# A change to a kernel

A Trainium2 kernel in raw Bass. Each change is traced through the code before it is run; then its result is given, and at the end why.

## The inputs

From the reference program:

~~~python
D_MODEL = 1024
BATCH = 1
SEQ = 256
DEPTH = 2
N_EVEN = (DEPTH + 1) // 2
N_ODD = DEPTH // 2
EPS = 1e-6
GM_GROUPS = 4
GM_CH = D_MODEL // 8
GM_WIDTH = GM_GROUPS * GM_CH
GM_CHUNK = 128
POOL_WINDOWS = (2, 4, 8, 16)
POOL_GROUPS = len(POOL_WINDOWS)
POOL_CH = D_MODEL // 8
POOL_WIDTH = POOL_GROUPS * POOL_CH
POOL_MAXW = max(POOL_WINDOWS)
EVEN_IN = 2 * GM_WIDTH + POOL_WIDTH
EVEN_MIX = GM_WIDTH + POOL_WIDTH
DA_HEADS = D_MODEL // 128
DA_QK_DIM = 64
DA_V_DIM = 2 * DA_QK_DIM
DA_Q_WIDTH = DA_HEADS * 2 * DA_QK_DIM
DA_V_WIDTH = DA_HEADS * DA_V_DIM
ODD_IN = 2 * DA_Q_WIDTH + DA_V_WIDTH
Q_BLOCK = 128
ROPE_THETA = 10000.0
PEER_HEADS = 8
PEER_NKEYS = 128
PEER_EXPERTS = PEER_NKEYS * PEER_NKEYS
PEER_QDIM = 256
PEER_HALF = PEER_QDIM // 2
PEER_TOPK = 16
PEER_TOKEN_BLOCK = 128
DEPTH_2 = 1
N_MEM = 256
D_MIX = D_MODEL
HEAD_DIM = 64
RET_WIDTH = D_MIX // 2
RWKV_WIDTH = D_MIX - RET_WIDTH
RET_HEADS = RET_WIDTH // HEAD_DIM
RWKV_HEADS = RWKV_WIDTH // HEAD_DIM
def setup_inputs(seed=0):
    out = dict(first_inputs(seed))
    for name, value in second_inputs(seed + 1).items():
        if name != "x":
            out[name + "_2"] = value
    return out
def setup_inputs(seed=0):
    import zlib
    import numpy as np
    out = dict(_drawn_inputs(seed))
    spreads = {}
    factors = {'norm_mix': 3.981,
     'norm_ffn': 3.41,
     'ev_g_v': 8.0,
     'ev_b_s': 7.454,
     'ev_pool_scale': 6.049,
     'od_lam_q1': 8.0,
     'od_g_sub': 7.06,
     'ret_gn_w_2': 2.876,
     'ret_gn_b_2': 7.042,
     'rwkv_w_up_2': 8.0,
     'rwkv_a0_2': 3.865,
     'rwkv_a_up_2': 3.745,
     'rwkv_k_k_2': 3.352,
     'rwkv_k_a_2': 2.755,
     'rwkv_gn_w_2': 3.26,
     'rwkv_gn_b_2': 7.379,
     'norm_xattn_2': 8.0,
     'norm_mem_2': 7.089,
     'norm_mlp_2': 5.928}
    for name, (base, spread) in spreads.items():
        noise = np.random.default_rng([zlib.crc32(name.encode()), seed]).standard_normal(out[name].shape)
        drawn = base * np.exp(spread * noise) if base else spread * noise
        out[name] = __import__('jax').numpy.asarray(drawn.astype(out[name].dtype))
    for name, factor in factors.items():
        out[name] = (out[name] * factor).astype(out[name].dtype)
    return out
~~~

## The kernel

This version passes the check below. Parts that the changes do not touch are left out, as marked.

~~~python
import math
import numpy as np
import concourse.bass as bass
from concourse import mybir
F32 = mybir.dt.float32
F32R = mybir.dt.float32r
I32 = mybir.dt.int32
U32 = mybir.dt.uint32
ALU = mybir.AluOpType
ACT = mybir.ActivationFunctionType
AX_X = mybir.AxisListType.X
P = 128
D = 1024
KB = D // P
T = 256
TT = T // P
BANK = 512
RING = 4
HEADS, TOPK, KEYS = 8, 16, 128
CHUNK = 64
# ... lines 21 to 27 left out
def shape_constants():
# ... lines 29 to 40 left out
    parts = [
        ("ident", eye), ("ones", np.ones((P, P))), ("half_ones", same_half), ("rot", rot),
        ("iota", np.tile(p, (P, 1))), ("iota16", np.tile(np.arange(16), (P, 1))),
# ... lines 44 to 48 left out
    at = 0
# ... lines 50 to 73 left out
    before = (s < t) & chunk_same
# ... lines 75 to 85 left out
        self.sem = nc.alloc_semaphore(name)
        self.base = 0
    def at(self, n):
        return n + self.base
    def close(self, raised):
        self.base += raised
# ... lines 92 to 100 left out
        self.tiles, self.count, self.first = tiles, count, first
def view(t, at, n, w):
    return t[:, at:at + n * w].rearrange("p (n w) -> p n w", w=w)
# ... lines 104 to 106 left out
        self.at = sb("pick_at", [P, TT, 2, TOPK], U32)
# ... lines 108 to 118 left out
class Core:
    def __init__(self, nc, dram):
        self.nc, self.dram = nc, dram
        sb = lambda name, shape, dt=F32: nc.alloc_sbuf_tensor(name, shape, dt)
        aligned = lambda: (nc.sbuf_base + 31) // 32 * 32
        def over(name, shape, dt, start):
            return nc.alloc_sbuf_tensor_at(name, shape, dt, offset=start)
        arena_at = aligned()
        self.arena = sb("arena", [P, P * T])
# ... lines 128 to 130 left out
        self.h_low = sb("h_low", [P, KB, T], F32R)
        self.scratch = over("scratch", [P, 2 * KB * T], F32, h_at)
        self.act_high = over("act_high", [P, RING, T], F32R, h_at)
        self.act_low = over("act_low", [P, RING, T], F32R, h_at + RING * T * 4)
        self.hidden_high = over("hidden_high", [P, 32, T], F32R, arena_at + 4 * 10240)
        self.hidden_low = over("hidden_low", [P, 32, T], F32R, arena_at + 4 * 18432)
# ... lines 137 to 146 stand in the diff
        self.gain = sb("gain", [P, 4, KB])
        self.trig = sb("trig", [P, 4, T])
        self.pick = Picks(sb)
        self.bank = [nc.alloc_psum_tensor(f"bank{i}", [P, BANK], F32) for i in range(8)]
        self.flags = {}
        self.segments = []
        self.next_segment = 0
    def sig(self, name):
        if name not in self.flags:
            self.flags[name] = Signal(self.nc, name)
        return self.flags[name]
    def c(self, name):
        a, b = CONST[name]
        return self.const[:, a:b]
    def col(self, name, n=None):
        a, b = COLS[name]
        return self.cols[:, a:b] if n is None else self.cols[:, a + n:a + n + 1]
    def add_segment(self, name):
        tiles = self.dram[name]
        first = self.segments[-1].first + self.segments[-1].count if self.segments else 0
        self.segments.append(Segment(tiles, tiles.shape[0], first))
    def load_tile(self, sp, seg, n, slot):
        sp.wait_ge(self.sig("tiles_used").sem, n + (seg.first + 1))
        sp.dma_start(self.raw[:, slot, :], seg.tiles[n]).then_inc(self.sig(f"slot{slot}_loaded").sem, 16)
# ... lines 171 to 174 left out
    def stream(self, sp, seg, k):
# ... lines 176 to 180 left out
    def take_segment(self):
        k = self.next_segment
        self.next_segment += 1
        return self.segments[k], k
    def make_high(self, act, seg, n, slot):
        act.wait_ge(self.sig(f"slot{slot}_loaded").sem, n * (16 // RING) + 16 * (seg.first // RING + 1))
        self.nc.scalar.activation(self.high[:, slot, :], self.raw[:, slot, :], ACT.Identity) \
            .then_inc(self.sig("high_ready").sem, 1)
    def make_low(self, eng, seg, n, slot):
        eng.wait_ge(self.sig("high_ready").sem, n + (seg.first + slot + 1))
        eng.tensor_tensor(self.low[:, slot, :], self.raw[:, slot, :], self.high[:, slot, :].bitcast(F32), ALU.subtract) \
            .then_inc(self.sig(f"low{slot}_ready").sem, 1)
    def wait_turn(self, pe, seg, turn, slot):
        pe.wait_ge(self.sig(f"low{slot}_ready").sem, turn + (seg.first // RING + 1))
    def paced(self, eng, seg, per_turn, ahead, make, finish, every=1):
        turns = seg.count // per_turn
        for n in range(ahead):
            make(0, n)
        def turn(i, last):
# ... lines 200 to 208 left out
    def norm(self, src, gain, shift, scaled, dst=None):
        nc, sig = self.nc, self.sig
        squared, summed, rooted, step = (sig(n) for n in ("squared", "square_sums", "rooted", "dve_step"))
# ... lines 212 to 214 left out
        with nc.Block() as block:
# ... lines 216 to 237 left out
            def _(pe):
# ... lines 239 to 241 left out
                    mm = nc.tensor.matmul(sums, self.c("ones"), scaled[:, k, :], start=(k == 0), stop=(k == KB - 1))
                mm.then_inc(summed.sem, 1)
# ... lines 244 to 262 left out
    def split(self, src, high, low):
        nc, rounded = self.nc, self.sig("norm_rounded")
        pairs = src.shape[1] // 2
        with nc.Block() as block:
            @block.scalar
            def _(act):
                for n in range(pairs):
                    nc.scalar.activation(high[:, 2 * n:2 * n + 2, :], src[:, 2 * n:2 * n + 2, :], ACT.Identity).then_inc(rounded.sem, 1)
# ... lines 271 to 277 left out
    def product(self, out, slot, rhs, k, start, stop):
        high, low = self.high[:, slot, k * P:(k + 1) * P], self.low[:, slot, k * P:(k + 1) * P]
        skip = not (start or stop)
        mm = None
# ... lines 282 to 284 left out
    def linear(self, engine, take, groups=1, rhs=None):
        nc, sig = self.nc, self.sig
        free, used = sig("bank_free"), sig("tiles_used")
        rhs_high, rhs_low = rhs or (self.h_high, self.h_low)
        seg, k = self.take_segment()
        blocks = seg.count // groups
        per_turn = RING * groups
        with nc.Block() as block:
            @block.sync
            def _(sp):
                self.stream(sp, seg, k)
            @block.tensor
            def _(pe):
                with pe.Fori(0, blocks // RING) as turn:
                    for b in range(RING):
                        pe.wait_ge(free.sem, turn * RING + free.at(b + 1 - RING))
                        for g in range(groups):
                            slot = (b * groups + g) % RING
                            pe.wait_ge(sig(f"low{slot}_ready").sem,
# ... lines 304 to 308 left out
            def take_out(eng):
                def finish(i, t):
                    b = t // groups
                    eng.wait_ge(used.sem, i * per_turn + (seg.first + RING + t + 1))
                    take(i * RING + b, self.bank[b][:, 0:T]).then_inc(free.sem, 1)
                return finish
            def make_high(act):
                return lambda i, t: self.make_high(act, seg, i * per_turn + (t - t % RING), t % RING)
            def make_low(eng, slots):
                def make(i, t):
                    if t % RING in slots:
                        self.make_low(eng, seg, i * per_turn + (t - t % RING), t % RING)
                return make
            nothing = lambda i, t: None
            @block.scalar
            def _(act):
                self.paced(act, seg, per_turn, RING - 1, make_high(act), take_out(act) if engine == "scalar" else nothing, groups)
            @block.vector
            def _(dve):
                self.paced(dve, seg, per_turn, RING - 1, make_low(dve, (0, 2)), take_out(dve) if engine == "vector" else nothing, groups)
            @block.gpsimd
            def _(pool):
                self.paced(pool, seg, per_turn, RING - 1, make_low(pool, (1, 3)), nothing)
# ... lines 332 to 334 left out
    def add_to_x(self, gate=None):
# ... lines 336 to 341 left out
    def load(self, eng, pairs):
        loaded = self.sig("small_loaded")
        for dst, name in pairs:
            eng.dma_start(dst, self.dram[name]).then_inc(loaded.sem, 16)
        eng.wait_ge(loaded.sem, loaded.at(16 * len(pairs)))
        return 16 * len(pairs)
def setup(core):
    nc, sig = core.nc, core.sig
    loaded, step, sined = sig("small_loaded"), sig("dve_step"), sig("angles_ready")
    pos = core.scratch[:, 0:2 * T].bitcast(I32)
    pos_f = view(core.scratch, 2 * T, 2, T)
    turns = core.scratch[:, 4 * T:5 * T]
    angle = view(core.scratch, 5 * T, 4, T)
    n = [0]
    with nc.Block() as block:
        @block.sync
        def _(sp):
            core.first_tiles(sp, 0)
        @block.scalar
        def _(act):
            n[0] = core.load(act, [(core.const[:], "resident"), (core.cols[:], "cols"), (pos, "positions")] +
                             [(core.x[:], "x")])
            nc.scalar.activation(core.gain[:, 0, :], core.col("c"), ACT.Silu)
            act.wait_ge(sined.sem, sined.at(1))
            nc.scalar.activation(core.trig[:], angle, ACT.Sin)
        @block.vector
# ... lines 368 to 375 stand in the diff
            link(nc.vector.tensor_copy(pos_f, pos.rearrange("p (n t) -> p n t", n=2)))
            for which, freq in enumerate(("inv_freq_a", "inv_freq_b")):
                for quarter in range(2):
                    out = angle[:, 2 * which + quarter, :]
                    link(nc.vector.tensor_scalar(out, pos_f[:, which, :], core.c(freq), None, ALU.mult))
                    link(nc.vector.tensor_scalar(turns, out, 1.0 / (2 * math.pi), 0.25 * quarter, ALU.mult, ALU.add))
                    link(nc.vector.tensor_scalar(turns, turns, ROUND, None, ALU.add))
                    link(nc.vector.tensor_scalar(turns, turns, ROUND, None, ALU.subtract))
                    high = 6.28125
                    mid = float(np.float32(np.round((2 * math.pi - high) * 2 ** 20) / 2 ** 20))
                    low = 2 * math.pi - high - mid
# ... lines 387 to 389 left out
                    if quarter:
                        link(nc.vector.tensor_scalar(out, out, math.pi / 2, None, ALU.add))
                    link(nc.vector.tensor_scalar(out, out, 3.1415925, -3.1415925, ALU.min, ALU.max))
            nc.vector.memset(core.scratch[:, 11 * T:11 * T + 1], 0.0).then_inc(sined.sem, 1)
            step.used = link.n
    step.close(step.used)
# ... lines 396 to 473 stand in the diff
        if n % 4 == 3 or n == len(src) - 1:
            mm.then_inc(raised.sem, 1)
def token_major(core, jobs):
    nc, sig = core.nc, core.sig
    turned, kept = sig("turned"), sig("turned_kept")
    groups = []
    for src, dst in jobs:
        blocks = src.shape[1]
# ... lines 482 to 484 left out
    with nc.Block() as block:
        @block.tensor
        def _(pe):
            for n, (src, dst, t, b) in enumerate(groups):
                if n >= 4:
                    pe.wait_ge(kept.sem, kept.at(n - 3))
                transposes(core, pe, [src[:, b + i, t * P:(t + 1) * P] for i in range(4)], [core.bank[n % 4]], turned)
        @block.scalar
        def _(act):
            for n, (src, dst, t, b) in enumerate(groups):
                act.wait_ge(turned.sem, turned.at(n + 1))
                nc.scalar.activation(dst[:, t, b * P:(b + 4) * P], core.bank[n % 4][:], ACT.Identity).then_inc(kept.sem, 1)
    turned.close(len(groups))
    kept.close(len(groups))
def even_mixer(core):
    nc, sig, A = core.nc, core.sig, core.arena
# ... lines 501 to 505 left out
    spatial, bias = view(A, 8192, 4, P), view(A, 8704, 4, P)
# ... lines 507 to 509 left out
    step, loaded = sig("dve_step"), sig("small_loaded")
# ... lines 511 to 515 left out
    with nc.Block() as block:
        @block.sync
        def _(sp):
            n[0] = core.load(sp, [(spatial, "ev_w_s"), (bias, "ev_b_s"), (inv_count, "inv_count"),
                                    (w_pool, "ev_w_pool"), (mask, "even_mask")])
# ... lines 521 to 524 left out
                mm = nc.tensor.matmul(mean, core.c("ones"), v[:, g, :], start=(g == 0), stop=(g == 3))
# ... lines 526 to 528 left out
                mm = nc.tensor.matmul(var, core.c("ones"), squares[:, g, :], start=(g == 0), stop=(g == 3))
            mm.then_inc(vars_.sem, 1)
        @block.scalar
        def _(act):
            nc.scalar.activation(v, v, ACT.Gelu).then_inc(gelus.sem, 1)
            nc.scalar.activation(u, u, ACT.Gelu)
            act.wait_ge(vars_.sem, vars_.at(1))
            nc.scalar.activation(root, var, ACT.Sqrt, bias=core.c("eps"), scale=1.0 / 512).then_inc(rooted.sem, 1)
# ... lines 537 to 589 left out
        def _(act):
            for g in range(4):
                act.wait_ge(pools.sem, pools.at(g + 1))
                nc.scalar.activation(cat[:, 4 + g, :], core.bank[4 + g][:, 0:T], ACT.Identity, scale=core.col("ev_pool_scale", g))
# ... lines 594 to 603 left out
    nc, sig, A = core.nc, core.sig, core.arena
    queries, keys = view(A, 0, 16, T), view(A, 4096, 16, KEYS)
    core.linear("scalar", core.copy_to(queries))
    scored, kept, loaded = sig("keys_scored"), sig("key_scores_kept"), sig("small_loaded")
# ... lines 608 to 610 left out
        def _(sp):
            n[0] = core.load(sp, [(A[:, 4096:4096 + 16 * KEYS], f"peer_keys{layer}")])
# ... lines 613 to 625 left out
        def _(act):
            for g in range(TT * 4):
                act.wait_ge(scored.sem, scored.at(g + 1))
                nc.scalar.activation(core.arena[:, SCORES_AT + g * BANK:SCORES_AT + (g + 1) * BANK], core.bank[g % 4][:], ACT.Identity) \
                    .then_inc(kept.sem, 1)
# ... lines 631 to 633 left out
def peer_scores(core, layer):
    nc, sig = core.nc, core.sig
    used, free, step, picked = sig("tiles_used"), sig("bank_free"), sig("dve_step"), sig("experts_picked")
    seg, k = core.take_segment()
    acts = view(core.arena, 0, P, T)
# ... lines 639 to 642 left out
    with nc.Block() as block:
        @block.sync
        def _(sp):
            core.stream(sp, seg, k)
# ... lines 647 to 657 left out
        def _(pool):
            core.paced(pool, seg, RING, RING - 1, lambda i, t: core.make_low(pool, seg, i * RING + (t - t % RING), t % RING),
                       lambda i, t: None)
        @block.scalar
        def _(act):
            def high(i, t):
# ... lines 664 to 680 left out
        def _(dve):
            link = Chain(step, dve)
            for h in range(HEADS):
# ... lines 684 to 720 left out
                iota = core.c("iota16").unsqueeze(1).to_broadcast([P, 16, 16])
# ... lines 722 to 738 left out
def peer_gates(core, layer):
    nc, sig, b = core.nc, core.sig, core.pick
    exped, gated, turned, step = sig("gates_exped"), sig("gates_ready"), sig("turned"), sig("dve_step")
    gates = b.expo[:].rearrange("p t h k -> p (t h) k")
    total = b.total[:]
    with nc.Block() as block:
        @block.scalar
        def _(act):
            nc.scalar.activation(b.expo[:], b.expo[:], ACT.Exp).then_inc(exped.sem, 1)
        @block.vector
        def _(dve):
# ... lines 750 to 756 left out
            for n in range(3):
                dve.wait_ge(turned.sem, turned.at(n + 1))
                nc.vector.tensor_copy(b.by_pick[:, n, :], core.bank[n][:, 0:T])
        @block.tensor
        def _(pe):
            for n in range(3):
# ... lines 763 to 765 left out
                else:
                    src = [b.chosen[:, n, t, :] for t in range(TT)]
                transposes(core, pe, src, [core.bank[n]], turned)
    step.close(step.used)
    turned.close(3)
    exped.close(1)
# ... lines 772 to 812 stand in the diff
    seg, k = core.take_segment()
    acts = view(core.arena, 0, P, T)
    out = [core.bank[4 + d // 2][:, (d % 2) * T:(d % 2 + 1) * T] for d in range(KB)]
    with nc.Block() as block:
        @block.sync
        def _(sp):
            core.stream(sp, seg, k)
        @block.tensor
        def _(pe):
# ... lines 822 to 824 left out
            with pe.Fori(0, P // RING) as turn:
                for slot in range(RING):
                    core.wait_turn(pe, seg, turn, slot)
                    pe.wait_ge(split.sem, turn * RING + split.at(slot + 1))
# ... lines 829 to 835 left out
            mm.then_inc(summed.sem, 1)
        def high(act):
            def make(i, t):
                core.make_high(act, seg, i * RING + (t - t % RING), t % RING)
                nc.scalar.activation(core.act_high[:, t % RING, :], acts[:, i * RING + t, :], ACT.Identity).then_inc(rounded.sem, 1)
            return make
        @block.scalar
        def _(act):
            def pace(i, t):
                act.wait_ge(used.sem, i * RING + (seg.first + RING + t + 1))
            core.paced(act, seg, RING, RING - 1, high(act), pace)
        @block.vector
        def _(dve):
            def make(i, t):
                dve.wait_ge(rounded.sem, i * RING + rounded.at(t + 1))
                slot = t % RING
                nc.vector.tensor_tensor(core.act_low[:, slot, :], acts[:, i * RING + t, :], core.act_high[:, slot, :].bitcast(F32),
                                        ALU.subtract).then_inc(split.sem, 1)
# ... lines 854 to 856 left out
            dve.wait_ge(summed.sem, summed.at(1))
# ... lines 858 to 860 left out
        def _(pool):
            def make(i, t):
                if t % 2:
                    core.make_low(pool, seg, i * RING + (t - t % RING), t % RING)
            core.paced(pool, seg, RING, RING - 1, make, lambda i, t: None)
# ... lines 866 to 875 left out
def rope(core, src, dst, pairs, cos, sin):
    nc, sig = core.nc, core.sig
    swapped, taken, straight = sig("halves_swapped"), sig("halves_taken"), sig("straight_ready")
    step = sig("dve_step")
# ... lines 880 to 882 left out
    with nc.Block() as block:
        @block.tensor
        def _(pe):
            for n in range(pairs):
                if n >= 4:
                    pe.wait_ge(taken.sem, taken.at(n - 3))
# ... lines 889 to 891 left out
        def _(pool):
            for n in range(pairs):
                nc.gpsimd.tensor_tensor(dst[:, 2 * n:2 * n + 2, :], src[:, 2 * n:2 * n + 2, :], cosb, ALU.mult) \
                    .then_inc(straight.sem, 1)
        @block.vector
        def _(dve):
            link = Chain(step, dve)
            for n in range(pairs):
                dve.wait_ge(swapped.sem, swapped.at(n + 1))
                i = nc.vector.tensor_tensor(side[:, n % 4], core.bank[n % 4][:].rearrange("p (n t) -> p n t", n=2), sinb, ALU.mult)
                i.then_inc(taken.sem, 1)
                dve.wait_ge(taken.sem, taken.at(n + 1))
                dve.wait_ge(straight.sem, straight.at(n + 1))
                part = dst[:, 2 * n:2 * n + 2, :]
# ... lines 906 to 910 left out
def block_rms(core, src, blocks, ones, count, eps, squares, root, centre=None):
    nc, sig = core.nc, core.sig
    step, meaned, squared, summed, rooted = (sig(n) for n in ("dve_step", "mean_ready", "squared", "square_sums", "rooted"))
# ... lines 914 to 916 left out
    with nc.Block() as block:
# ... lines 918 to 928 left out
        def _(act):
            for n in range(banks):
                act.wait_ge(summed.sem, summed.at(n + 1))
                nc.scalar.activation(root_f[:, n * BANK:(n + 1) * BANK], core.bank[4 + n][:], ACT.Sqrt, bias=eps,
                                     scale=1.0 / count).then_inc(rooted.sem, 1)
        @block.vector
        def _(dve):
            link = Chain(step, dve)
            for n in range(banks):
                part = slice(n * BANK, (n + 1) * BANK)
# ... lines 939 to 956 left out
    nc, sig, A = core.nc, core.sig, core.arena
    proj, turned, tokens, o = view(A, 0, 24, T), view(A, 6144, 16, T), view(A, 10240, 2, 8 * P), view(A, 12288, 8, T)
# ... lines 959 to 964 left out
    product, gain = A[:, 22164:22164 + 64], A[:, 22228:22229]
# ... lines 966 to 968 left out
    step, loaded, act_step = sig("dve_step"), sig("small_loaded"), sig("lam_exped")
# ... lines 970 to 972 left out
        def _(sp):
            n[0] = core.load(sp, [(mask, "attn_mask"), (lam, "od_lam")])
# ... lines 975 to 987 left out
        def _(act):
            act.wait_ge(sig("lam_summed").sem, sig("lam_summed").at(1))
            nc.scalar.activation(minus_lam[:, 0:2], minus_lam[:, 0:2], ACT.Exp).then_inc(act_step.sem, 1)
# ... lines 991 to 994 left out
    scored, peaked, exped, weighed, flipped, kept, mixed = (sig(x) for x in (
        "heads_scored", "heads_peaked", "heads_exped", "heads_weighed", "heads_flipped", "flips_kept", "heads_mixed"))
# ... lines 997 to 1088 left out
        def _(dve):
            nc.vector.scalar_tensor_tensor(out=o, in0=o, scalar=gain, in1=root, op0=ALU.mult, op1=ALU.mult)
# ... lines 1091 to 1093 left out
    core.norm(core.x, core.col(gain), None, view(core.arena, 0, 8, T), dst=core.x)
# ... lines 1095 to 1101 left out
    nc, sig, A = core.nc, core.sig, core.arena
    proj, turned, tokens = view(A, 0, 31, T), view(A, 10496, 8, T), view(A, 12544, 2, 4 * P)
# ... lines 1104 to 1111 left out
        def _(sp):
            n[0] = core.load(sp, [(A[:, 13568:13568 + 8 * 384], "decay")])
# ... lines 1114 to 1138 left out
        def _(act):
            for b in range(4):
                act.wait_ge(mixed.sem, mixed.at(2 * b + 2))
                nc.scalar.activation(y[:, b, :], core.bank[4 + b][:, 0:T], ACT.Identity)
# ... lines 1143 to 1147 left out
    gated, step = sig("gate_activated"), sig("dve_step")
    with nc.Block() as block:
        @block.scalar
        def _(act):
            nc.scalar.activation(squares, proj[:, 12:16], ACT.Silu).then_inc(gated.sem, 1)
# ... lines 1153 to 1163 left out
    nc, sig, A = core.nc, core.sig, core.arena
    proj, cat = view(A, 0, 31, T), view(A, 20736, 8, T)
    step, act_step = sig("dve_step"), sig("act_step")
# ... lines 1167 to 1170 left out
    low = proj[:, 28]
# ... lines 1172 to 1176 left out
        def _(sp):
            n[0] = core.load(sp, [(up, "rwkv_up"), (g_up, "rwkv_g_up"), (g_up_tail, "rwkv_g_up_tail")])
# ... lines 1179 to 1194 left out
    sig_w, a, gate, kk, squares, norm = area(0), area(2), area(3), area(4), area(5), area(6)
# ... lines 1196 to 1218 left out
        def _(dve):
            for b in range(4):
                nc.vector.tensor_scalar(kk[:, b, :], k[:, b, :], core.col("rwkv_k_k_2", b), None, ALU.mult)
    hidden.close(1)
    sums.close(4)
    squared, summed, rooted = sig("squared"), sig("square_sums"), sig("rooted")
# ... lines 1225 to 1230 left out
        def _(sp):
            cols[0] = core.load(sp, [(reset, "reset")])
# ... lines 1233 to 1250 left out
        def _(pe):
            pe.wait_ge(squared.sem, squared.at(1))
            for i in range(2):
                mm = nc.tensor.matmul(core.bank[i][:], core.c("half_ones"), flat(squares)[:, i * BANK:(i + 1) * BANK], start=True, stop=True)
            mm.then_inc(summed.sem, 1)
        @block.scalar
        def _(act):
            act.wait_ge(summed.sem, summed.at(1))
            for i in range(2):
                j = nc.scalar.activation(flat(norm)[:, i * BANK:(i + 1) * BANK], core.bank[i][:], ACT.Sqrt)
            j.then_inc(rooted.sem, 1)
# ... lines 1262 to 1266 left out
    upto, before, inverse, rest = area(7), area(8), area(9), area(10)
    a_in, b_out, k_out, r_in, b_end, k_end = area(5), area(6), area(9), area(7), area(11), area(12)
    logs = area(13)
    chunks = lambda x: x.rearrange("p n (c t) -> p (n c) t", t=CHUNK)
# ... lines 1271 to 1292 left out
        def _(act):
            act.wait_ge(exped.sem, exped.at(1))
            for dst, src, scale in ((upto, decay_sum, 1.0), (before, before, 1.0), (inverse, decay_sum, -1.0), (rest, rest, 1.0)):
                nc.scalar.activation(dst, src, ACT.Exp, scale=scale).then_inc(exped.sem, 1)
# ... lines 1297 to 1312 left out
        def _(sp):
            n[0] = core.load(sp, [(core.scratch[:, 2048:2048 + 8 * P], "rwkv_masks")])
# ... lines 1315 to 1340 left out
            def _(pool):
                for g in range(8):
                    nc.gpsimd.tensor_copy(inv[:, g, :], core.c("ident"))
                    nc.gpsimd.tensor_copy(inv_T[:, g, :], core.c("ident"))
# ... lines 1345 to 1439 left out
    part = lambda h: slice(64 * (h % 2), 64 * (h % 2) + 64)
# ... lines 1441 to 1500 left out
def cross_attention(core):
    nc, sig, A = core.nc, core.sig, core.arena
    scratch, mem, q, kv = view(A, 0, 8, T), view(A, 2048, 8, T), view(A, 4096, 8, T), view(A, 6144, 16, T)
# ... lines 1504 to 1506 left out
    loaded, step = sig("small_loaded"), sig("dve_step")
# ... lines 1508 to 1512 left out
        def _(sp):
            n[0] = core.load(sp, [(mem, "mem")])
# ... lines 1515 to 1518 left out
    scored, peaked, exped, weighed, flipped, kept, mixed, mixed_taken = (sig(x) for x in (
        "heads_scored", "heads_peaked", "heads_exped", "heads_weighed", "heads_flipped", "flips_kept", "heads_mixed", "mixed_taken"))
    scale = 1.0 / 16
    with nc.Block() as block:
        @block.tensor
        def _(pe):
# ... lines 1525 to 1533 left out
            for h in range(4):
# ... lines 1535 to 1544 left out
                pe.wait_ge(kept.sem, kept.at(h + 1))
# ... lines 1546 to 1554 left out
        def _(dve):
            link = Chain(step, dve)
            for h in range(4):
                dve.wait_ge(scored.sem, scored.at(h + 1))
                link(nc.vector.tensor_reduce(small[:, 0:2], core.bank[h % 2][:].rearrange("p (i m) -> p i m", i=2), AX_X, ALU.max))
                nc.vector.tensor_scalar(small[:, 2:4], small[:, 0:2], -scale, None, ALU.mult).then_inc(peaked.sem, 1)
# ... lines 1561 to 1568 left out
        def _(act):
            for h in range(5):
                if h < 4:
# ... lines 1572 to 1574 left out
                    for i in range(2):
                        j = nc.scalar.activation(probs[:, 2 * (h % 2) + i, :], core.bank[h % 2][:, i * T:(i + 1) * T], ACT.Exp,
                                                 bias=small[:, 2 + i:3 + i], scale=scale, accum_out=small[:, 4 + i:5 + i])
                    j.then_inc(exped.sem, 1)
                if h >= 1:
                    act.wait_ge(mixed.sem, mixed.at(h))
                    nc.scalar.activation(o[:, 2 * h - 2:2 * h, :], core.bank[4 + (h - 1) % 2][:].rearrange("p (b t) -> p b t", b=2),
                                         ACT.Identity).then_inc(mixed_taken.sem, 1)
                if h < 4:
                    act.wait_ge(flipped.sem, flipped.at(h + 1))
                    s = slice(2 * (h % 2), 2 * (h % 2) + 2)
                    nc.scalar.activation(probs_T[:, s, :], core.bank[2 + h % 2][:].rearrange("p (m t) -> p m t", m=2),
                                         ACT.Identity).then_inc(kept.sem, 1)
# ... lines 1588 to 1592 left out
def mlp(core):
# ... lines 1594 to 1597 left out
    def squared_relu(n, bank):
        part = hidden[:, n, :]
        nc.vector.tensor_scalar(part, bank, 0.0, None, ALU.max).then_inc(positive.sem, 1)
# ... lines 1601 to 1607 left out
def column_blocks(w):
    k, n = w.shape
    w = w.reshape(k // D, KB, P, n // P, P).transpose(3, 0, 2, 1, 4)
    return np.ascontiguousarray(w.reshape(-1, P, KB * P))
def columns(*vectors):
# ... lines 1613 to 1615 left out
def layouts(i):
# ... lines 1617 to 1620 left out
        at = COLS_AT[0]
# ... lines 1622 to 1626 left out
    for layer in range(2):
# ... lines 1628 to 1637 left out
    mu = np.asarray(i["rwkv_mu_2"]).reshape(-1)
    add("rwkv_mu_2", mu[:14 * P])
    add("rwkv_mu_tail", np.concatenate([mu[14 * P:]] * 4))
    out["cols"] = np.ascontiguousarray(np.concatenate(names, axis=1))
    out["x"] = tokens_last(i["x"])
    out["mem"] = tokens_last(i["mem_2"])
# ... lines 1644 to 1651 stand in the diff
        out[f"peer_v{layer}"] = np.ascontiguousarray(i["peer_v"][layer].reshape(P, P, D))
    out["ev_w_in"] = column_blocks(i["ev_w_in"][0])
    out["ev_w_s"] = np.ascontiguousarray(i["ev_w_s"][0].transpose(2, 0, 1))
    out["ev_b_s"] = np.ascontiguousarray(np.tile(i["ev_b_s"].reshape(1, 4, P), (P, 1, 1)))
    out["ev_w_pool"] = np.ascontiguousarray(i["ev_w_pool"][0].transpose(1, 0, 2))
    out["ev_w_out"] = column_blocks(i["ev_w_out"][0])
# ... lines 1658 to 1664 left out
    out["rwkv_g_up"] = np.ascontiguousarray(i["rwkv_g_up_2"][0][:P])
    out["rwkv_g_up_tail"] = np.ascontiguousarray(i["rwkv_g_up_2"][0][P:])
    out["w_out_2"] = column_blocks(i["w_out_2"][0])
    out["xattn_w_q"] = column_blocks(i["xattn_w_q_2"][0])
    out["xattn_w_kv"] = column_blocks(i["xattn_w_kv_2"][0])
    out["xattn_w_o"] = column_blocks(i["xattn_w_o_2"][0])
# ... lines 1671 to 1683 stand in the diff
    ("norm1", lambda core: mixer_norm(core, 1)),
    ("odd", odd_mixer),
    ("peer1", lambda core: peer(core, 1)),
    ("first_end", lambda core: norm_in_place(core, "final_norm")),
    ("norm2", lambda core: core.norm(core.x, core.col("norm_mix_2"), None, view(core.arena, 0, 8, T))),
    ("second_mixer", second_mixer),
# ... lines 1690 to 1692 left out
def store(core, out):
    nc = core.nc
    stored = core.sig("stored")
    with nc.Block() as block:
        @block.sync
        def _(sp):
            sp.dma_start(out, core.x[:]).then_inc(stored.sem, 16)
            sp.wait_ge(stored.sem, 16)
def program(nc, dram, out, steps=STEPS, source=None):
    core = Core(nc, dram)
    for name in SEGMENTS:
        core.add_segment(name)
    for _, step in steps:
# ... lines 1706 to 1710 left out
def kernel(**inputs):
# ... lines 1712 to 1716 left out
    arrays, dram = {}, {}
    for name, a in layouts({k: _np.asarray(v) for k, v in inputs.items()}).items():
        arrays[f"{name}_dram"] = a
        dram[name] = nc.dram_tensor(f"{name}_dram", a.shape, _mybir.dt.from_np(a.dtype), kind="ExternalInput").ap()
# ... lines 1721 to 1724 left out
~~~

## The check

Each version is built for the chip and then run in the instruction-level simulator with its race detector on. The run must end, and the outputs must be finite and agree with the reference within bounds. A version can fail by a data race, a semaphore race, a deadlock, NaN or inf, wrong values, a read of memory that it has not written, or a refusal by the build. The simulator fills memory that was never written with NaN and refuses most reads of bytes that still belong to an earlier tile. The race detector takes semaphore waits and drains, with what follows from them, as order. Queue order serves between TensorE's matmuls and transposes, except in the row-tile case below; on another engine it does not order a compute instruction's write after an earlier compute instruction's read, whatever the distance. It also counts as data races, when nothing orders them, two engines on one PSUM bank and 32-partition quadrant, reads included; two matmuls from different row tiles of one tiling mode into one bank and quadrant; and two Pool instructions in which different Q7 cores both read or both write the same 16 partitions, the cores being counted from each operand's start partition. A wait on an engine's compute instruction covers its earlier compute instructions. Most reads of SBUF or PSUM bytes last written under another tensor's name are refused, padding included.

## Change 1, to the kernel above

~~~diff
--- before.py
+++ after.py
@@ -137,10 +137,11 @@
         raw_at = aligned()
         self.raw = sb("weight_raw", [P, RING, KB * P])
         self.low = over("weight_low", [P, RING, KB * P], F32R, raw_at)
+        high_at = aligned()
         self.high = sb("weight_high", [P, RING, KB * P], F32R)
+        self.spare = over("spare", [P, RING, KB * P], F32, high_at)
         self.work = sb("work", [P, 512])
-        self.c_high = sb("c_high", [P, KB], F32R)
-        self.c_low = sb("c_low", [P, KB], F32R)
+        self.silu = sb("silu", [P, KB])
         self.const = sb("const", [P, dram["resident"].shape[1]])
         self.cols = sb("cols", [P, dram["cols"].shape[1]])
         self.mod = sb("mod", [P, 2, 48])
@@ -368,8 +369,11 @@
         def _(dve):
             link = Chain(step, dve)
             nc.vector.memset(core.scratch[:, 9 * T:9 * T + 1], 0.0).then_inc(sig("bank_free").sem, RING)
-            nc.vector.memset(core.scratch[:, 14 * T:14 * T + 1], 0.0).then_inc(sig("row_ready").sem, 1)
-            nc.vector.memset(core.scratch[:, 12 * T:12 * T + 1], 0.0).then_inc(sig("gates_taken").sem, 2)
+            for i, name in enumerate(("next_row_kept", "next_row_turned", "next_block_used")):
+                nc.vector.memset(core.scratch[:, 15 * T + i:15 * T + i + 1], 0.0).then_inc(sig(name).sem, 1)
+            for i, name in enumerate(("chunk_used", "row_kept", "row_turned")):
+                nc.vector.memset(core.scratch[:, 14 * T + i:14 * T + i + 1], 0.0).then_inc(sig(name).sem, 4)
+            nc.vector.memset(core.scratch[:, 12 * T:12 * T + 1], 0.0).then_inc(sig("gates_taken").sem, 4)
             nc.vector.memset(core.scratch[:, 13 * T:13 * T + 1], 0.0).then_inc(sig("gates_spread").sem, 2)
             nc.vector.memset(core.scratch[:, 10 * T:10 * T + 1], 0.0).then_inc(sig("tiles_used").sem, RING)
             dve.wait_ge(loaded.sem, loaded.at(16 * 4))
@@ -396,78 +400,77 @@
     sined.close(1)
     loaded.close(n[0])
     sig("bank_free").close(RING)
-    sig("row_ready").close(1)
-def modulation(core, layer):
+def modulation_blocks(core, pe, tiles, row):
+    mm = None
+    for n, tile in enumerate(tiles):
+        for c in range(KB):
+            mm = core.nc.tensor.matmul(row[0:1, n * P:(n + 1) * P], core.silu[:, c:c + 1], tile[:, c * P:(c + 1) * P],
+                                       start=(c == 0), stop=(c == KB - 1))
+    return mm
+def row_to_columns(core, link, row, turned, mod, first, blocks):
+    nc = core.nc
+    link(nc.vector.transpose(turned[0:32, 0:blocks * P], row[0:32, 0:blocks * P]))
+    parts = turned[0:32, 0:blocks * P].rearrange("p (n g i) -> p n g i", n=blocks, g=4)
+    for g in range(4):
+        i = nc.vector.tensor_copy(mod[32 * g:32 * g + 32, bass.ds(first, blocks)], parts[:, :, g, 0])
+    return i
+def modulation_gains(core, dve, link, layer):
+    nc = core.nc
+    mod = core.mod[:, layer, :]
+    link(nc.vector.tensor_tensor(mod, mod, core.col(f"ada_b{layer}"), ALU.add))
+    for which, name in enumerate(("norm_mix", "norm_ffn")):
+        scale = mod[:, (3 * which + 1) * KB:(3 * which + 2) * KB]
+        link(nc.vector.scalar_tensor_tensor(out=core.gain[:, 2 * layer + which, :], in0=scale, scalar=1.0,
+                                            in1=core.col(f"{name}{layer}"), op0=ALU.add, op1=ALU.mult))
+def modulation(core):
     nc, sig = core.nc, core.sig
-    used, step, silu_kept, silu_split = sig("tiles_used"), sig("dve_step"), sig("silu_kept"), sig("silu_split")
-    row_taken, row_ready, column_ready = sig("row_taken"), sig("row_ready"), sig("column_ready")
-    seg, k = core.take_segment()
-    silu = core.work[:, 256:256 + KB]
-    rows = core.scratch[0:1, 0:2 * BANK].rearrange("p (b n) -> p b n", b=2)
-    columns = core.bank[4]
-    mod = core.mod[:, layer, :]
-    chunks = seg.count // RING
+    step, silu_kept, used, summed, kept, turned_ = (sig(n) for n in (
+        "dve_step", "silu_kept", "chunk_used", "row_ready", "row_kept", "row_turned"))
+    chunks = 48 // 4
+    tiles = core.dram["ada_w0"].rearrange("(q n) p c -> q p n c", n=4)
+    buffers = [core.arena[:, 4096 * b:4096 * (b + 1)].rearrange("p (n c) -> p n c", n=4) for b in range(4)]
+    rows = core.scratch[0:32, 0:4 * BANK].rearrange("p (b n) -> p b n", b=4)
+    turned = core.scratch[0:32, 4 * BANK:5 * BANK]
     with nc.Block() as block:
         @block.sync
         def _(sp):
-            core.stream(sp, seg, k)
-        @block.scalar
-        def _(act):
-            nc.scalar.activation(silu, core.col("c"), ACT.Silu).then_inc(silu_kept.sem, 1)
-            act.wait_ge(silu_kept.sem, silu_kept.at(1))
-            nc.scalar.activation(core.c_high[:], silu, ACT.Identity).then_inc(silu_kept.sem, 1)
-            def finish(i, t):
-                if t == RING - 1:
-                    act.wait_ge(used.sem, i * RING + (seg.first + RING + t + 1))
-                    nc.scalar.activation(rows[:, 0, :], core.bank[0][0:1, :], ACT.Identity).then_inc(row_ready.sem, 1)
-                    act.wait_ge(row_taken.sem, i + row_taken.at(1))
-                    nc.scalar.activation(mod[:, bass.ds(i * RING, RING)], columns[:, 0:RING], ACT.Identity).then_inc(column_ready.sem, 1)
-            core.paced(act, seg, RING, RING - 1, lambda i, t: core.make_high(act, seg, i * RING + (t - t % RING), t % RING), finish)
-        def lows(slots):
-            def make(eng):
-                def one(i, t):
-                    if t % RING in slots:
-                        core.make_low(eng, seg, i * RING + (t - t % RING), t % RING)
-                core.paced(eng, seg, RING, RING - 1, one, lambda i, t: None)
-            return make
-        block.gpsimd(lows((1, 3)))
+            with sp.Fori(0, chunks // 4) as turn:
+                for b in range(4):
+                    sp.wait_ge(used.sem, turn * 4 + used.at(b + 1))
+                    sp.dma_start(buffers[b], tiles[turn * 4 + b]).then_inc(sig(f"chunk{b}_loaded").sem, 16)
+        @block.scalar
+        def _(act):
+            nc.scalar.activation(core.silu[:], core.col("c"), ACT.Silu).then_inc(silu_kept.sem, 1)
+            act.wait_ge(silu_kept.sem, silu_kept.at(2))
+            with act.Fori(0, chunks // 4) as turn:
+                for b in range(4):
+                    act.wait_ge(summed.sem, turn * 4 + summed.at(b + 1))
+                    act.wait_ge(turned_.sem, turn * 4 + turned_.at(b + 1))
+                    nc.scalar.activation(rows[0:1, b, :], core.bank[b][0:1, :], ACT.Identity).then_inc(kept.sem, 1)
         @block.tensor
         def _(pe):
-            pe.wait_ge(silu_split.sem, silu_split.at(1))
-            with pe.Fori(0, chunks) as turn:
-                pe.wait_ge(row_ready.sem, turn + row_ready.at(0))
-                for slot in range(RING):
-                    core.wait_turn(pe, seg, turn, slot)
-                    for j in range(2):
-                        c = 2 * slot + j
-                        high, low = (w[:, slot, j * BANK:(j + 1) * BANK] for w in (core.high, core.low))
-                        for i, (x, w) in enumerate(((core.c_high, high), (core.c_low, high), (core.c_high, low))):
-                            mm = nc.tensor.matmul(core.bank[0][0:1, :], x[:, c:c + 1], w, start=(c + i == 0), stop=(c == KB - 1 and i == 2))
-                    mm.then_inc(used.sem, 1)
-                pe.wait_ge(row_ready.sem, turn + row_ready.at(1))
-                for j in range(4):
-                    mm = nc.tensor.matmul(columns[:, j:j + 1], rows[:, 0, j * P:(j + 1) * P], core.c("ones")[0:1, 0:1],
-                                          start=True, stop=True)
-                mm.then_inc(row_taken.sem, 1)
+            pe.wait_ge(silu_kept.sem, silu_kept.at(1))
+            with pe.Fori(0, chunks // 4) as turn:
+                for b in range(4):
+                    pe.wait_ge(sig(f"chunk{b}_loaded").sem, turn * 16 + 16)
+                    pe.wait_ge(kept.sem, turn * 4 + kept.at(b + 1))
+                    modulation_blocks(core, pe, [buffers[b][:, n] for n in range(4)], core.bank[b]).then_inc(summed.sem, 1)
+                    nc.tensor.matmul(core.bank[7][0:1, 0:1], core.silu[:, 0:1], core.silu[:, 0:1], start=True, stop=True) \
+                        .then_inc(used.sem, 1)
         @block.vector
         def _(dve):
             link = Chain(step, dve)
-            dve.wait_ge(silu_kept.sem, silu_kept.at(2))
-            nc.vector.tensor_tensor(core.c_low[:], silu, core.c_high[:].bitcast(F32), ALU.subtract).then_inc(silu_split.sem, 1)
-            lows((0, 2))(dve)
-            dve.wait_ge(column_ready.sem, column_ready.at(chunks))
-            link(nc.vector.tensor_tensor(mod, mod, core.col(f"ada_b{layer}"), ALU.add))
-            for which, name in enumerate(("norm_mix", "norm_ffn")):
-                scale = mod[:, (3 * which + 1) * KB:(3 * which + 2) * KB]
-                link(nc.vector.scalar_tensor_tensor(out=core.gain[:, 2 * layer + which, :], in0=scale, scalar=1.0,
-                                                    in1=core.col(f"{name}{layer}"), op0=ALU.add, op1=ALU.mult))
+            nc.vector.memset(rows, 0.0).then_inc(silu_kept.sem, 1)
+            for n in range(chunks):
+                dve.wait_ge(kept.sem, kept.at(4 + n + 1))
+                link(row_to_columns(core, link, rows[:, n % 4, :], turned, core.mod[:, 0, :], 4 * n, 4))
+                nc.vector.memset(core.work[:, 500:501], 0.0).then_inc(turned_.sem, 1)
+            modulation_gains(core, dve, link, 0)
             step.used = link.n
     step.close(step.used)
     silu_kept.close(2)
-    silu_split.close(1)
-    row_ready.close(chunks)
-    row_taken.close(chunks)
-    column_ready.close(chunks)
+    for s in (used, summed, kept, turned_):
+        s.close(chunks)
 def transposes(core, pe, src, dst_banks, raised):
     for n, block in enumerate(src):
         mm = core.nc.tensor.transpose(dst_banks[n // 4][:, (n % 4) * P:(n % 4 + 1) * P], block, core.c("ident"))
@@ -772,41 +775,109 @@
     gated.close(1)
 def peer_weigh(core, layer):
     nc, sig, b = core.nc, core.sig, core.pick
-    onehots, spread, taken = sig("onehots_ready"), sig("gates_spread"), sig("gates_taken")
+    seconds, firsts, spread, taken = (sig(n) for n in ("seconds_ready", "firsts_ready", "gates_spread", "gates_taken"))
+    distant, negated, step = sig("distances_ready"), sig("firsts_negated"), sig("dve_step")
     acts = view(core.arena, 0, P, T)
     first, second, gate = (b.by_pick[:, n, :] for n in range(3))
-    hot = view(core.scratch, 0, 16, P)
+    hot_first, hot_second = view(core.scratch, 0, 8, P), view(core.scratch, 1024, 8, P)
     iota = core.c("iota")
-    turns = T // 8
-    with nc.Block() as block:
-        @block.vector
-        def _(dve):
-            with dve.Fori(0, turns) as turn:
-                for g in range(2):
-                    dve.wait_ge(spread.sem, turn * 2 + spread.at(g + 1))
+    turns, groups = T // 16, 4
+    beside = layer == 0
+    row_summed, row_kept, row_turned, block_used = (sig(n) for n in ("next_row_ready", "next_row_kept", "next_row_turned", "next_block_used"))
+    blocks = [core.spare[:, n, :] for n in range(3)]
+    row, turned = core.scratch[0:32, 2048:2048 + 3 * P], core.scratch[0:32, 2560:2560 + 3 * P]
+    with nc.Block() as block:
+        def scatter(turn):
+            parts = turned.rearrange("p (n g i) -> p n g i", n=3, g=4)
+            for g in range(4):
+                i = nc.vector.tensor_copy(core.mod[32 * g:32 * g + 32, 1, bass.ds(turn * 3, 3)], parts[:, :, g, 0])
+            return i
+        if beside:
+            @block.sync
+            def _(sp):
+                with sp.Fori(0, turns) as turn:
+                    for n in range(3):
+                        sp.wait_ge(block_used.sem, turn + block_used.at(1))
+                        sp.dma_start(blocks[n], core.dram["ada_w1"][turn * 3 + n]).then_inc(sig(f"next_block{n}_loaded").sem, 16)
+        @block.scalar
+        def _(act):
+            act.wait_ge(negated.sem, negated.at(1))
+            with act.Fori(0, turns) as turn:
+                for g in range(groups):
+                    act.wait_ge(spread.sem, turn * groups + spread.at(g + 1))
+                    part = hot_first[:, 4 * (g % 2):4 * (g % 2) + 4, :]
                     for u in range(4):
-                        token = turn * 8 + 4 * g + u
-                        nc.vector.tensor_scalar(hot[:, 4 * g + u, :], iota, first[:, bass.ds(token, 1)], None, ALU.is_equal)
-                        i = nc.vector.tensor_scalar(hot[:, 8 + 4 * g + u, :], iota, second[:, bass.ds(token, 1)],
-                                                    gate[:, bass.ds(token, 1)], ALU.is_equal, ALU.mult)
-                    i.then_inc(onehots.sem, 1)
-                for g in range(2):
-                    dve.wait_ge(spread.sem, turn * 2 + spread.at(g + 3))
-                    part = acts[:, :, bass.ds(turn * 8 + 4 * g, 4)]
-                    nc.vector.tensor_tensor(part, part, core.bank[g][:].rearrange("p (u i) -> p i u", u=4), ALU.mult) \
-                        .then_inc(taken.sem, 1)
+                        i = nc.scalar.activation(part[:, u, :], iota, ACT.Abs, bias=first[:, bass.ds(turn * 16 + 4 * g + u, 1)])
+                    i.then_inc(distant.sem, 1)
+                    act.wait_ge(distant.sem, turn * groups + distant.at(g + 1))
+                    nc.scalar.activation(part, part, ACT.Relu, bias=core.c("ones")[:, 0:1], scale=-1.0).then_inc(firsts.sem, 1)
+                if beside:
+                    act.wait_ge(row_summed.sem, turn + row_summed.at(1))
+                    act.wait_ge(row_turned.sem, turn + row_turned.at(1))
+                    nc.scalar.activation(row[0:1, :], core.bank[5][0:1, 0:3 * P], ACT.Identity).then_inc(row_kept.sem, 1)
+        @block.vector
+        def _(dve):
+            link = Chain(step, dve)
+            link(nc.vector.memset(row, 0.0))
+            nc.vector.tensor_scalar(first, first, -1.0, None, ALU.mult).then_inc(negated.sem, 1)
+            step.used = link.n
+            def onehots(turn, g):
+                dve.wait_ge(spread.sem, turn * groups + spread.at(g + 1))
+                for u in range(4):
+                    token = turn * 16 + 4 * g + u
+                    i = nc.vector.tensor_scalar(hot_second[:, 4 * (g % 2) + u, :], iota, second[:, bass.ds(token, 1)],
+                                                gate[:, bass.ds(token, 1)], ALU.is_equal, ALU.mult)
+                i.then_inc(seconds.sem, 1)
+            def weigh(turn, g):
+                dve.wait_ge(spread.sem, turn * groups + spread.at(g + 3))
+                part = acts[:, :, bass.ds(turn * 16 + 4 * g, 4)]
+                nc.vector.tensor_tensor(part, part, core.bank[g][:].rearrange("p (u i) -> p i u", u=4), ALU.mult) \
+                    .then_inc(taken.sem, 1)
+            onehots(0, 0)
+            def turn_body(turn, last):
+                for g in range(groups):
+                    if not (last and g == groups - 1):
+                        onehots(turn, g + 1)
+                    weigh(turn, g)
+            with dve.Fori(0, turns - 1) as turn:
+                turn_body(turn, False)
+                if beside:
+                    dve.wait_ge(row_kept.sem, turn + row_kept.at(1))
+                    nc.vector.transpose(turned, row).then_inc(row_turned.sem, 1)
+                    dve.wait_ge(row_turned.sem, turn + row_turned.at(2))
+                    scatter(turn)
+            turn_body(turns - 1, True)
+            if beside:
+                dve.wait_ge(row_kept.sem, row_kept.at(turns))
+                nc.vector.transpose(turned, row).then_inc(row_turned.sem, 1)
+                dve.wait_ge(row_turned.sem, row_turned.at(turns + 1))
+                link(scatter(turns - 1))
+                modulation_gains(core, dve, link, 1)
+                step.used = link.n
         @block.tensor
         def _(pe):
             with pe.Fori(0, turns) as turn:
-                for g in range(2):
-                    pe.wait_ge(onehots.sem, turn * 2 + onehots.at(g + 1))
-                    pe.wait_ge(taken.sem, turn * 2 + taken.at(g + 1))
+                for g in range(groups):
+                    pe.wait_ge(seconds.sem, turn * groups + seconds.at(g + 1))
+                    pe.wait_ge(firsts.sem, turn * groups + firsts.at(g + 1))
+                    pe.wait_ge(taken.sem, turn * groups + taken.at(g + 1))
                     for u in range(4):
-                        mm = nc.tensor.matmul(core.bank[g][:, u * P:(u + 1) * P], hot[:, 8 + 4 * g + u, :],
-                                              hot[:, 4 * g + u, :], start=True, stop=True)
+                        mm = nc.tensor.matmul(core.bank[g][:, u * P:(u + 1) * P], hot_second[:, 4 * (g % 2) + u, :],
+                                              hot_first[:, 4 * (g % 2) + u, :], start=True, stop=True)
                     mm.then_inc(spread.sem, 1)
-    for s in (onehots, spread, taken):
-        s.close(2 * turns)
+                    if beside and g < 3:
+                        pe.wait_ge(sig(f"next_block{g}_loaded").sem, turn * 16 + 16)
+                        if g == 0:
+                            pe.wait_ge(row_kept.sem, turn + row_kept.at(0))
+                        mm = modulation_blocks(core, pe, [blocks[g]], core.bank[5][:, g * P:(g + 1) * P])
+                        if g == 2:
+                            mm.then_inc(row_summed.sem, 1)
+                            nc.tensor.matmul(core.bank[7][0:1, 0:1], core.silu[:, 0:1], core.silu[:, 0:1], start=True, stop=True) \
+                                .then_inc(block_used.sem, 1)
+    step.close(step.used)
+    negated.close(1)
+    for s in (seconds, firsts, spread, taken, distant):
+        s.close(turns * groups)
 def peer_output(core, layer):
     nc, sig = core.nc, core.sig
     used, summed, rounded, split = sig("tiles_used"), sig("experts_summed"), sig("act_rounded"), sig("act_split")
@@ -1644,8 +1715,7 @@
     out["positions"] = np.ascontiguousarray(np.tile(np.concatenate(
         [i["positions"].reshape(1, T), i["positions_2"].reshape(1, T)], axis=1), (P, 1)))
     for layer in range(2):
-        w = i["ada_w"][layer].reshape(RING, 2, P, 12, BANK).transpose(3, 0, 2, 1, 4)
-        out[f"ada_w{layer}"] = np.ascontiguousarray(w.reshape(-1, P, KB * P))
+        out[f"ada_w{layer}"] = column_blocks(i["ada_w"][layer])
         out[f"peer_w_q{layer}"] = column_blocks(i["peer_w_q"][layer].reshape(D, -1))
         out[f"peer_keys{layer}"] = np.ascontiguousarray(i["peer_sub_keys"][layer].transpose(3, 0, 1, 2)).reshape(P, -1)
         out[f"peer_u{layer}"] = column_blocks(i["peer_u"][layer].T)
@@ -1671,13 +1741,12 @@
     out["mlp_w_up"] = column_blocks(i["mlp_w_up_2"][0])
     out["mlp_w_down"] = column_blocks(i["mlp_w_down_2"][0])
     return out
-SEGMENTS = ["ada_w0", "ada_w1", "ev_w_in", "ev_w_out", "peer_w_q0", "peer_u0", "peer_v0", "od_w_in", "od_w_out",
+SEGMENTS = ["ev_w_in", "ev_w_out", "peer_w_q0", "peer_u0", "peer_v0", "od_w_in", "od_w_out",
             "peer_w_q1", "peer_u1", "peer_v1", "w_in_2", "w_out_2", "xattn_w_q", "xattn_w_kv", "xattn_w_o",
             "mlp_w_up", "mlp_w_down"]
 STEPS = [
     ("setup", setup),
-    ("ada0", lambda core: modulation(core, 0)),
-    ("ada1", lambda core: modulation(core, 1)),
+    ("modulation", modulation),
     ("norm0", lambda core: mixer_norm(core, 0)),
     ("even", even_mixer),
     ("peer0", lambda core: peer(core, 0)),
~~~

### Trace

1. Hunks in order.
 - Core init: `spare` (F32) laid over `weight_high`; `c_high` and `c_low` replaced by `silu` [P, 8].
 - Setup: initial raises of `next_row_kept`, `next_row_turned`, `next_block_used` by 1; `chunk_used`, `row_kept`, `row_turned` by 4; `gates_taken` from 2 to 4; `row_ready` no longer raised.
 - Modulation: one block over 12 chunks, arena buffers 0 to 3, banks 0 to 3 and 7, rows and `turned` in `scratch`, semaphore `silu_kept` raised from two engines.
 - `peer_weigh`: 16 turns of 4 groups, banks 0 to 3; first one-hots on ACT, second ones on DVE; layer-1 modulation beside it in banks 5 and 7, `spare` and `scratch`.
 - Layouts: `ada_w` through `column_blocks`. SEGMENTS and STEPS: the ada segments go, and one `modulation` step replaces two.

2. Space and layout. `spare` starts at `aligned()` just before `high`, so it covers `weight_high`; growth is nil. `column_blocks` of a 1024 by 6144 matrix gives 48 tiles [P, 1024] with `tile[p, c*P+j] = w[c*P+p, n*P+j]`. `tiles` is (12, P, 4, 1024) and the buffers take 16384 of the arena's 32768 floats. This closes.

3. Do the chunk counts work? SP waits `turn * 4 + used.at(b + 1)` with 4 pre-raised and base 0: turn 0 needs 1 to 4 and passes; turn 1, b=0 needs 5, raised by the bank 7 matmul after chunk 0; turn 2, b=3 needs 12, raised after chunk 7. TensorE matmuls complete in program order by the Trainium skill's tensor engine page, so that later matmul's increment covers the chunk's reads. PE waits `kept` at 5 for turn 1, b=0, which is ACT's copy of chunk 0 out of bank 0. ACT waits `turned_` at 5, which follows DVE's transpose of chunk 0. DVE waits `kept.at(4 + n + 1)`: n=0 needs 5, n=11 needs 16 = 4 + 12. All agree.

4. Is the row-to-column turn right? The DVE transpose works on 32 by 32 blocks, so element 32b+i of row 0 lands at `turned[i, 32b]`. With b = 4n+g, `parts[:, :, g, 0]` gives element 128n+32g+i, copied to partition 32g+i, column first+n. Rows 1 to 31 are zeroed by `nc.vector.memset(rows, 0.0)`, and ACT writes row 0 only after `act.wait_ge(silu_kept.sem, silu_kept.at(2))`. The body of `Chain` is left out, so its exact wait placement is not judged here.

5. Who may satisfy the start of TensorE? Two increments exist on the same semaphore:
 `nc.scalar.activation(core.silu[:], ...).then_inc(silu_kept.sem, 1)` on ACT, and `nc.vector.memset(rows, 0.0).then_inc(silu_kept.sem, 1)` on DVE.
 TensorE has `pe.wait_ge(silu_kept.sem, silu_kept.at(1))`; base is 0, so it waits for 1. ACT's wait for 2 needs both, so it is sound. The wait for 1 is met by whichever lands first. Nothing orders the memset against the SiLU: DVE has no wait before it, and ACT has none before the activation. They follow the block entry independently.

6. Does another TensorE wait cover `silu`? The first trip then waits for `chunk0_loaded` at 16, raised by a DMA that SP issues after `used >= 1`, already met from setup; SP never waits for ACT. The next wait is `kept >= 1`, met by the initial 4. Then `modulation_blocks` reads `core.silu[:, c:c + 1]` as the stationary operand. With the memset first, the read precedes the only write of `silu`. DMA latency may hide this in time, but it gives no order. The wait at 1 is ambiguous on every build. The suspicion stands.

7. Group counts in `peer_weigh`. `gates_spread` starts at 2: the one-hots for g=0 and 1 need 1 and 2, g=2 needs 3, which is group 0 consumed by TensorE, freeing half 0 of both hot buffers. The last group, turn 15, g=3, needs 64, meaning 62 real groups. `weigh` needs g+3, group g's own spread. `gates_taken` starts at 4, so bank 0 in turn 1 needs 5, after `weigh(0, 0)`. ACT's `relu(1 - |iota - first|)` is the one-hot for integers, with `first` negated behind `negated.at(1)`. These close.

8. Row handshake beside it. `next_row_kept` starts at 1 and no printed close moves its base. DVE in turn 0 waits `row_kept.at(1)`, that is 1, already met. Then `nc.vector.transpose(turned, row)` reads `row` while ACT's `activation(row[0:1, :], core.bank[5]...)` may be writing it. Does `spread.at(6)` before it help? It covers TensorE's group 3, not ACT's copy, which ACT issues after its last `firsts` increment. So DVE's read and ACT's write are unordered, a data race. Likewise TensorE in turn 1 waits `turn + row_kept.at(0)` = 1, also met from setup, so it can write bank 5 against ACT's read from turn 0. By contrast `next_row_turned` is counted for its initial 1: DVE waits `at(2)` and at the end `at(turns + 1)`, whereas `row_kept` ends at `at(turns)`. This is a second, independent fault.

9. Remaining places. `next_block_used` starts at 1; turn 1 needs 2, raised after g=2 of turn 0. The three blocks are loaded once per turn and waited at `turn * 16 + 16`. `spare` is written by these DMAs and read under the same name. `blocks[g]` covers 3 × 16 = 48 blocks. These counts close.

10. Weighing. Two faults were found. The `silu_kept` wait comes in the modulation step, the first after setup, and is ambiguous on every schedule: unordered ACT and DVE increments can each meet TensorE's wait for 1. It is met before the consequent `silu` read, which is itself unordered and would otherwise be named a data race. The `next_row_kept` fault comes only in peer0. The forecast is a semaphore race at TensorE's first wait in modulation, with a data race as the alternative reading.

Verdict before the run: it fails with a semaphore race (chance of passing: 3 in 100).

### Result

The version failed with a semaphore race.

~~~text
SemaphoreRace: PE (I-256) waits for semaphore $117 silu_kept >= 1, which can be met by Activation (I-221) (incremented it to 1) and also by DVE (I-418) (incremented it to 2): on hardware the wait may pass after either.
~~~

## Trying a fix

Step 5 found this: PE's wait `silu_kept >= 1` can be met by Activation's SiLU (I-221) or DVE's row memset (I-418), so it must ask for both. Step 8's `next_row_kept` waits ignore the initial 1 and are raised by one too.

~~~diff
--- before.py
+++ after.py
@@ -450,5 +450,5 @@
         @block.tensor
         def _(pe):
-            pe.wait_ge(silu_kept.sem, silu_kept.at(1))
+            pe.wait_ge(silu_kept.sem, silu_kept.at(2))
             with pe.Fori(0, chunks // 4) as turn:
                 for b in range(4):
@@ -843,5 +843,5 @@
                 turn_body(turn, False)
                 if beside:
-                    dve.wait_ge(row_kept.sem, turn + row_kept.at(1))
+                    dve.wait_ge(row_kept.sem, turn + row_kept.at(2))
                     nc.vector.transpose(turned, row).then_inc(row_turned.sem, 1)
                     dve.wait_ge(row_turned.sem, turn + row_turned.at(2))
@@ -849,5 +849,5 @@
             turn_body(turns - 1, True)
             if beside:
-                dve.wait_ge(row_kept.sem, row_kept.at(turns))
+                dve.wait_ge(row_kept.sem, row_kept.at(turns + 1))
                 nc.vector.transpose(turned, row).then_inc(row_turned.sem, 1)
                 dve.wait_ge(row_turned.sem, row_turned.at(turns + 1))
@@ -869,5 +869,5 @@
                         pe.wait_ge(sig(f"next_block{g}_loaded").sem, turn * 16 + 16)
                         if g == 0:
-                            pe.wait_ge(row_kept.sem, turn + row_kept.at(0))
+                            pe.wait_ge(row_kept.sem, turn + row_kept.at(1))
                         mm = modulation_blocks(core, pe, [blocks[g]], core.bank[5][:, g * P:(g + 1) * P])
                         if g == 2:
~~~

Count 2 on `silu_kept` needs both increments, so `silu` is written before TensorE reads it. `next_row_kept` holds turn + 2 after ACT's copy of that turn: DVE now waits for that copy, and TensorE for the one before. The last wait is 17, which is 1 + 16. ACT's copy needs only the earlier transpose, so no cycle arises. What remains is a fault in lines left out or one hidden so far; a pass is likely. Chance of passing: 82 in 100.

The patched version passed the check.

The run confirms the four changed waits together (not run on a chip); none was tested alone. The patch cures the fault. It gives up TensorE starting before DVE's memset, which it does not need. "it must ask for both" is too strong: a semaphore raised by the SiLU alone would also do. "needs only the earlier transpose" is false: ACT's row copy also waits `turn + row_summed.at(1)`, and still no cycle arises.

## Why change 1 failed

The rule is the message's: a wait must not be satisfiable by either of two increments that nothing orders. Before the change ACT alone raised `silu_kept`, twice in its own order, and TensorE waited instead for `silu_split`, which DVE raised after a wait for both.

On a chip the order is really missing: with the memset first, nothing keeps TensorE from reading `core.silu` before ACT writes it. TensorE's other waits are for `chunk0_loaded` and for an already met `kept`. By the skill's fit, 2 + bytes / 436e3, the 2 MiB load takes about 6.8 µs. That probably hides the gap, so actual harm is unclear (not run).

The trace in hindsight. The forecast before the run was right. Steps 5 and 6 decided it.

Step 8 is partly false: "so it can write bank 5 against ACT's read from turn 0". Before that write TensorE waits `firsts` at 5. ACT raises that in turn 1, after its turn 0 row copy, and a wait on an engine's compute instruction covers its earlier compute instructions, so bank 5 was ordered. The patch's TensorE wait for `turn + row_kept.at(1)` therefore mends no race; it only states that order directly.

The other half of step 8 stands by the code, though no run showed it: `row_kept.at(1)` is met by setup's raise, and DVE's transpose races ACT's row copy. The patched version does not have it: it waits `turn + row_kept.at(2)`, and `row_kept.at(turns + 1)` at the end.

Step 4 left `Chain` unjudged. The patched version's pass shows no fault there.

To carry over. When a change lets a second engine raise a semaphore, check every wait on it: where each raise is by 1, as here, a wait for fewer than all the raises does not say whose work is done, unless each raise that it does not count is ordered after the wait or after the raises that it counts. Where a semaphore is raised in advance, recount each wait for a real event with that raise included.
